# A change to a kernel

A Trainium2 kernel in raw Bass. Each change is traced through the code before it is run; then its result is given, and at the end why.

## The inputs

From the reference program:

~~~python
D_MODEL = 1024
BATCH = 1
SEQ = 512
DEPTH = 2
GRID_W = 64
CTX_LEN = 256
N_MIXERS = 2
RET_HEADS = 4
RET_QK_DIM = D_MODEL // RET_HEADS
RET_V_DIM = 2 * D_MODEL // RET_HEADS
RET_CHUNK = 128
ROPE_BASE = 10000.0
NA_HEADS = 16
NA_HEAD_DIM = D_MODEL // NA_HEADS
NA_MAX_KH = 8
NA_KW = 16
FFN_DIM = 2816
CONV_W = 3
NORM_EPS = 1e-6
kernel_name = "hybrid_retention_natten_convffn_dit"
_drawn_inputs = setup_inputs
def setup_inputs(seed: int = 0) -> dict:
    key = jax.random.key(seed)
    ks = jax.random.split(key, 24)
    f32 = jnp.float32
    n_ret = (DEPTH + 1) // 2
    n_na = DEPTH // 2
    kh = min(NA_MAX_KH, SEQ // GRID_W)
    nrm = lambda k, shape, fan_in: jax.random.normal(k, shape, f32) * fan_in ** -0.5
    hk = RET_HEADS * RET_QK_DIM
    hv = RET_HEADS * RET_V_DIM
    dlog0 = jnp.asarray(np.log(-np.log(1.0 - 2.0 ** (-5.0 - np.arange(RET_HEADS)))).astype(np.float32))
    return {
        "x": jax.random.normal(ks[0], (BATCH, SEQ, D_MODEL), f32),
        "c": jax.random.normal(ks[1], (BATCH, D_MODEL), f32),
        "ctx": jax.random.normal(ks[2], (BATCH, CTX_LEN, D_MODEL), f32),
        "c_ctx": jax.random.normal(ks[3], (D_MODEL,), f32),
        "ada_w": nrm(ks[4], (DEPTH, D_MODEL, 6 * D_MODEL), D_MODEL),
        "ada_b": 0.02 * jax.random.normal(ks[5], (DEPTH, 6 * D_MODEL), f32),
        "norm1_w": 1.0 + 0.02 * jax.random.normal(ks[6], (DEPTH, D_MODEL), f32),
        "norm2_w": 1.0 + 0.02 * jax.random.normal(ks[7], (DEPTH, D_MODEL), f32),
        "ret_w_in": nrm(ks[8], (n_ret, D_MODEL, 2 * hk + 2 * hv), D_MODEL),
        "ret_decay_fwd": dlog0[None] + 0.01 * jax.random.normal(ks[9], (n_ret, RET_HEADS), f32),
        "ret_decay_bwd": dlog0[None] + 0.01 * jax.random.normal(ks[10], (n_ret, RET_HEADS), f32),
        "ret_w_out": nrm(ks[11], (n_ret, hv, D_MODEL), hv),
        "na_w_qkv": nrm(ks[12], (n_na, D_MODEL, 3 * D_MODEL), D_MODEL),
        "na_rpb": 0.02 * jax.random.normal(ks[13], (n_na, NA_HEADS, 2 * kh - 1, 2 * NA_KW - 1), f32),
        "na_w_out": nrm(ks[14], (n_na, D_MODEL, D_MODEL), D_MODEL),
        "ffn_w_up": nrm(ks[15], (DEPTH, D_MODEL, 2 * FFN_DIM), D_MODEL),
        "ffn_conv_w": nrm(ks[16], (DEPTH, CONV_W, 2 * FFN_DIM), CONV_W),
        "ffn_conv_b": 0.02 * jax.random.normal(ks[17], (DEPTH, 2 * FFN_DIM), f32),
        "ffn_w_down": nrm(ks[18], (DEPTH, FFN_DIM, D_MODEL), FFN_DIM),
        "final_norm_w": 1.0 + 0.02 * jax.random.normal(ks[19], (D_MODEL,), f32),
    }
def setup_inputs(seed=0):
    import zlib
    import numpy as np
    out = dict(_drawn_inputs(seed))
    spreads = {}
    factors = {'norm1_w': 2.852,
     'norm2_w': 3.109,
     'na_rpb': 49.229,
     'ffn_conv_b': 3.662,
     'final_norm_w': 7.915}
    for name, (base, spread) in spreads.items():
        noise = np.random.default_rng([zlib.crc32(name.encode()), seed]).standard_normal(out[name].shape)
        drawn = base * np.exp(spread * noise) if base else spread * noise
        out[name] = __import__('jax').numpy.asarray(drawn.astype(out[name].dtype))
    for name, factor in factors.items():
        out[name] = (out[name] * factor).astype(out[name].dtype)
    return out
~~~

## The kernel

This version passes the check below. Parts that the changes do not touch are left out, as marked.

~~~python
from contextlib import ExitStack, contextmanager
import numpy as np
import concourse.bass as bass
from concourse import mybir
F32 = mybir.dt.float32
F32R = mybir.dt.float32r
ALU = mybir.AluOpType
ACT = mybir.ActivationFunctionType
P = 128
D = 1024
KC = D // P
LAT, CTX = 512, 256
# ... lines 13 to 16 left out
VC = RV // P
# ... lines 18 to 34 left out
SMALL = (("cond", 16), ("norm_w", 40), ("ada_b", 96), ("dlog", 8), ("cos_r", 8), ("sin_r", 8),
         ("cos_c", 64), ("sin_c", 64), ("conv", 2 * FC * 8), ("ident", P))
# ... lines 37 to 56 left out
    for (t, base, n), (_, k) in zip(was, steps):
        t.base, t.n = base, n + trips * k
class AccLine:
# ... lines 60 to 66 left out
        before = self.taken[i].now()
        return i, full, (before if began else None), self.taken[i].up()
    def next_at(self, i, counted=True):
        turn, self.turn = self.turn, i
        got = self.next(counted)
        self.turn = turn
        return got
# ... lines 74 to 78 left out
def backbone(nc, x_in, weights, ada_first, ada, cond_rows, small_in, bias_in, masks_in, park, out):
    ctx = ExitStack()
    with ctx:
        def sem(name):
            return ctx.enter_context(nc.semaphore(name))
        def sb(name, shape, dt=F32, stack=ctx):
            return stack.enter_context(nc.sbuf_tensor(name, shape, dt))
# ... lines 86 to 98 left out
        nothing = sb("nothing", [P, 1])
        ones = sb("ones", [P, P])
        ss = sb("ss", [P, TOK])
        S = [sb(f"scratch{i}", [P, 1024 if i == 3 else 896]) for i in range(4)]
# ... lines 103 to 113 left out
        ident = cols["ident"]
# ... lines 115 to 156 left out
        acc = [ctx.enter_context(nc.psum_tensor(f"acc{i}", [P, 2 * LAT], F32)) for i in range(2)]
        o_ps = ctx.enter_context(nc.psum_tensor("o_ps", [P, VC, LAT], F32))
        sums = o_ps[:, 3, 0:2 * TT]
        spread = o_ps[:, 0:2, :].rearrange("p a t -> p (a t)")
        shifts = [o_ps[:, n % 2, 2 * n:2 * n + 2] for n in range(len(PE_SHIFTS))]
        acc_full = sem("acc_full")
        acc_taken = [sem("acc_taken0"), sem("acc_taken1")]
        const_in, masks_loaded = sem("const_in"), sem("masks_loaded")
# ... lines 165 to 170 left out
        shift_made, shift_taken, spread_copied, h_made = sem("shift_made"), sem("shift_taken"), sem("spread_copied"), sem("h_made")
# ... lines 172 to 174 left out
        sq_done, sq_added = sem("sq_done"), sem("sq_added")
        sums_done, root_done, roots_ready, spread_done = sem("sums_done"), sem("root_done"), sem("roots_ready"), sem("spread_done")
# ... lines 177 to 179 left out
        rope_done, qk_hi_done, qk_lo_done = sem("rope_done"), sem("qk_hi_done"), sem("qk_lo_done")
# ... lines 181 to 196 left out
        def value_groups(first):
            a0 = [(4 + j, acc[0][:, j * LAT:(j + 1) * LAT]) for j in range(2)]
            if not first:
                return a0, [], [(t, o_ps[:, t, :]) for t in range(4)]
            return a0, [(j, acc[1][:, j * LAT:(j + 1) * LAT]) for j in range(2)], [(t, o_ps[:, t, :]) for t in (2, 3)]
        def score_place(i, c0, n):
            at = (i % 2) * LAT + c0
            return acc[1][:, at:at + n]
        block = ctx.enter_context(nc.Block())
        @block.sync
        def _(sp):
            sp.dma_start(small[:, :], small_in).then_inc(const_in, 16)
# ... lines 209 to 227 left out
        def _(pool):
            nc.gpsimd.memset(ones[:, :], 1.0).then_inc(set_up, 1)
# ... lines 230 to 253 left out
            load_rel(0, 0)
            load_rel(0, 1)
            pool.wait_ge(masks_loaded, 16)
            pool.wait_ge(set_up, 2 + len(zeros))
            pool.wait_ge(rel_in, rels.up(32))
            make_bias(0)
            make_bias(1)
            with turns(pool, NP - 1, [(rels, 32), (biases, 6), (taken, 8)]) as c:
                pool.wait_ge(bias_done, biases.now())
                load_rel(c + 1, 0)
                load_rel(c + 1, 1)
                pool.wait_ge(rel_in, rels.up(32))
                for hh in range(2):
                    pool.wait_ge(s_taken, taken.up(4) + 1)
                    make_bias(hh)
            pool.wait_ge(npv_done, 2 * NP)
            pool.wait_ge(parked, 16)
            pool.dma_start(x[:, 0:4, 0:LAT], park[:, 0:4, :]).then_inc(x_back[0], 16)
            pool.dma_start(x[:, 4:KC, 0:LAT], park[:, 4:KC, :]).then_inc(x_back[1], 16)
        @block.tensor
        def _(pe):
            A = AccLine()
            chunk, diags = Tally(), Tally()
            squares_added, h_split, p_split, gates_split, act_split = (Tally() for _ in range(5))
            v_split, qk_split = Tally(), Tally()
            slot = [0]
            out_at, out_w, out_tiles = [0], [None], {}
            def open_acc():
                i, _, before, _ = A.next()
                if before is not None:
                    pe.wait_ge(acc_taken[i], before)
                return acc[i]
            def open_at(i):
                _, _, before, _ = A.next_at(i)
                if before is not None:
                    pe.wait_ge(acc_taken[i], before)
                return acc[i]
            def next_chunk(spare=None):
                pe.wait_ge(lo_split, chunk.up())
                if spare is not None:
                    return spare
                i = slot[0]
                slot[0] = 1 - i
                return w_hi[i], w_lo[i]
            def product(tile, w, blocks, hi, lo, parts, ready=None):
                last = len(blocks) - 1
                for n, b in enumerate(blocks):
                    if ready is not None:
                        ready(n)
                    for m, (wt, mv) in enumerate(((w[0], hi), (w[0], lo), (w[1], hi))):
                        for c0, cn, _ in parts:
                            mm = nc.tensor.matmul(tile[:, c0:c0 + cn], wt[:, b * P:(b + 1) * P], mv[:, n, c0:c0 + cn],
                                                  start=(n == 0 and m == 0), stop=(n == last and m == 2))
                mm.then_inc(acc_full, 1)
            def project(hi, lo, parts, ready=None):
                w = next_chunk()
# ... lines 310 to 320 stand in the diff
                if n == 0:
                    pe.wait_ge(spread_copied, 1)
                elif n > 1:
                    pe.wait_ge(shift_taken, n - 1)
                for j in range(KC):
                    mm = nc.tensor.matmul(shifts[n], ada_start[k][:, 1, j * P:(j + 1) * P], silu_c[:, j, :],
                                          start=(j == 0), stop=(j == KC - 1))
                mm.then_inc(shift_made, 1)
            def token_sums(n, width):
                pe.wait_ge(sq_added, squares_added.up(n))
                for t in range(width // P):
                    mm = nc.tensor.matmul(sums[:, 2 * t:2 * t + 2], ss[:, t * P:(t + 1) * P], ones[:, 0:2], start=True, stop=True)
                mm.then_inc(sums_done, 1)
            def spread_roots(parts):
                pe.wait_ge(roots_ready, diags.up())
                for t in range((parts[-1][0] + parts[-1][1]) // P):
# ... lines 337 to 345 stand in the diff
                    mm = nc.tensor.matmul(sums[:, 2 * t:2 * t + 2], ss[:, t * P:(t + 1) * P], ones[:, 0:2],
                                          start=(t == 0), stop=False)
                mm.then_inc(sq_added, 1)
                keep_busy(4)
                pe.wait_ge(sq_done, squares_added.now())
                for t in range(width // P):
                    mm = nc.tensor.matmul(sums[:, 2 * t:2 * t + 2], S[1][:, t * P:(t + 1) * P], ones[:, 0:2],
                                          start=False, stop=(t == width // P - 1))
                mm.then_inc(sums_done, 1)
            def project_two(parts, ready, spare, tiles=None):
                jobs = []
                for j in range(2):
                    w = next_chunk(spare if j else None)
                    jobs.append((open_acc() if tiles is None else open_at(tiles[j]), w))
                for n in range(KC):
                    ready(n)
                    for tile, w in jobs:
                        for m, (wt, mv) in enumerate(((w[0], h_hi), (w[0], h_lo), (w[1], h_hi))):
                            for c0, cn, _ in parts:
                                mm = nc.tensor.matmul(tile[:, c0:c0 + cn], wt[:, n * P:(n + 1) * P], mv[:, n, c0:c0 + cn],
                                                      start=(n == 0 and m == 0), stop=(n == KC - 1 and m == 2))
                        if n == KC - 1:
                            mm.then_inc(acc_full, 1)
            def h_ready(first):
                return lambda n: pe.wait_ge(h_lo_done, first + n + 1)
            def head_front(first):
                if first:
                    ready = h_ready(h_split.now())
                    h_split.up(KC)
                    token_values(True, ready)
                for _ in range(4):
                    project(h_hi, h_lo, PARTS)
                if not first:
                    out_projection()
                    token_values(False, None)
            def token_values(first, ready):
                groups = value_groups(first)
                open_at(0)
                if first:
                    open_at(1)
                for s in range(4):
                    wh, wl = next_chunk()
                    for d in range(2):
                        k, last = 2 * s + d, s == 3 and d == 1
                        if ready is not None:
                            ready(k)
                        for group, full in zip(groups, (acc_full, acc_full, v_full)):
                            for t, tile in group:
                                for m, (hs, ws) in enumerate(((h_hi, wh), (h_lo, wh), (h_hi, wl))):
                                    mm = nc.tensor.matmul(tile, hs[:, k, t * P:(t + 1) * P], ws[:, d * RV:(d + 1) * RV],
                                                          start=(k == 0 and m == 0), stop=(last and m == 2))
# ... lines 397 to 403 stand in the diff
                        shift_row(PE_SHIFTS[2 + s])
            def scores(i):
                _, _, before, _ = A.next_at(1)
                if i == 0:
                    pe.wait_ge(acc_taken[1], before)
                    pe.wait_ge(qk_lo_done, qk_split.up(4))
                elif i > 1:
                    pe.wait_ge(acc_taken[1], before - 1)
                for k0, q0, qn, c0, _, _, _ in BLOCKS[i]:
                    tile = score_place(i, c0, qn)
                    for d in range(2):
                        for m, (kt, q_left) in enumerate(((qk_hi, qk_hi), (qk_hi, qk_lo), (qk_lo, qk_hi))):
                            mm = nc.tensor.matmul(tile, kt[:, d, k0:k0 + P], q_left[:, 2 + d, q0:q0 + qn],
                                                  start=(d == 0 and m == 0), stop=(d == 1 and m == 2))
                mm.then_inc(acc_full, 1)
            def values(i):
                context = i == 6
                pe.wait_ge(p_lo_done, p_split.up())
                for vc in range(VC):
                    tile = acc[0][:, vc * CTX:(vc + 1) * CTX] if context else o_ps[:, vc, :]
                    for n, (_, _, qn, p0, _, _, t) in enumerate(BLOCKS[i]):
                        c0 = t * RV + vc * P
                        for m, (vt, pt) in enumerate(((vg_hi, p_hi), (vg_hi, p_lo), (vg_lo, p_hi))):
                            mm = nc.tensor.matmul(tile, vt[:, c0:c0 + P], pt[i % 2][:, p0:p0 + qn],
                                                  start=((context or i == 0) and n == 0 and m == 0),
                                                  stop=(i >= 5 and n == len(BLOCKS[i]) - 1 and m == 2))
                mm.then_inc(acc_full if context else pv_done, 1)
            def project_at(i, ready=None):
                w = next_chunk()
                product(open_at(i), w, range(KC), h_hi, h_lo, PARTS, ready)
            def head_attention(first):
                if first:
                    project_at(0)
                scores(0)
                scores(1)
# ... lines 439 to 444 stand in the diff
                        scores(i + 2)
                open_at(0)
                values(6)
                project_at(1)
                token_sums(VC, TOK)
                project_at(0, lambda n: spread_roots(PARTS) if n == 3 else None)
                project_at(1)
            def out_projection(final=False):
                if not final:
                    pe.wait_ge(gate_lo, gates_split.up(VC))
                hi = vg_hi[:, :].rearrange("p (k t) -> p k t", k=VC)
                lo = vg_lo[:, :].rearrange("p (k t) -> p k t", k=VC)
                if final:
                    w = next_chunk()
                    tiles = []
                    for n0, n1 in ((0, VC - 1), (VC - 1, VC)):
                        pe.wait_ge(gate_lo, gates_split.up(n1 - n0))
                        for m in range(2):
                            if n0 == 0:
                                tiles.append(open_acc())
                            for n in range(n0, n1):
                                for p, (wt, mv) in enumerate(((w[0], hi), (w[0], lo), (w[1], hi))):
                                    for c0, cn, _ in PARTS:
                                        mm = nc.tensor.matmul(tiles[m][:, c0:c0 + cn], wt[:, (m * VC + n) * P:(m * VC + n + 1) * P],
                                                              mv[:, n, c0:c0 + cn], start=(n == 0 and p == 0),
                                                              stop=(n == VC - 1 and p == 2))
                            if n1 == VC:
                                mm.then_inc(acc_full, 1)
                for _ in range(1 if final else 0, OUT_SLOTS):
                    w = next_chunk()
                    for m in range(2):
                        product(open_acc(), w, range(m * VC, (m + 1) * VC), hi, lo, PARTS)
            def ffn(parts, spare):
                ready = h_ready(h_split.now())
                first = True
                for size in GROUPS:
                    at = act_split.now()
                    def act_ready(n):
                        pe.wait_ge(act_lo_done, at + n + 1)
                    if first:
                        h_split.up(KC)
                        project_two(parts, ready, spare)
                    with turns(pe, size - first, A.steps(2) + [(chunk, 2)]):
                        project(h_hi, h_lo, parts)
                        project(h_hi, h_lo, parts)
                    first = False
                    act_split.up(size)
                    outputs_start(size, parts, act_ready)
                    with turns(pe, 3, A.steps(2) + [(chunk, 2)]):
                        for _ in range(2):
                            w = next_chunk()
                            product(open_acc(), w, range(size), act_hi, act_lo, parts)
            def outputs_start(size, parts, ready):
                jobs = []
                def some(job, n0, n1):
                    tile, w = jobs[job]
# ... lines 501 to 507 left out
                    if n1 == size:
                        mm.then_inc(acc_full, 1)
# ... lines 510 to 518 left out
            def block_scores(i):
                hh, a = divmod(i, QB)
                pe.wait_ge(s_taken, s_left.now() + max(i, 1))
                tile = o_ps[:, 1 + i % 2, :]
# ... lines 523 to 528 left out
            def turn_probs(i):
# ... lines 530 to 532 left out
                for t in range(TILES[a][1] + 2):
                    mm = nc.tensor.transpose(tile[:, t * P:(t + 1) * P], prob[a][:, t * P:(t + 1) * P], ident)
                mm.then_inc(acc_full, 1)
            def pair_values(hh):
# ... lines 537 to 539 left out
                for n, t in enumerate((4, 5, 0, 1, 2, 3)):
                    a0, a1 = (0, QB) if t >= 4 else (max(0, t - 1), min(QB, t + 2))
                    for m, (vt, pt) in enumerate(((nv_hi, pt_hi), (nv_hi, pt_lo), (nv_lo, pt_hi))):
                        mm = nc.tensor.matmul(o_ps[:, 0, a0 * P:a1 * P], vt[:, t, hh, :], pt[:, t, a0 * P:a1 * P],
# ... lines 544 to 547 left out
            def part(job, n0, n1, ready=None):
                tile, w, parts, done, hi, lo = job
                for n in range(n0, n1):
                    if ready is not None:
# ... lines 552 to 558 left out
            def values_or_keys():
                w = next_chunk()
                return open_at(1), w, PARTS, acc_full, h_hi, h_lo
            def queries():
# ... lines 563 to 565 left out
                return o_ps[:, 3, :], next_chunk(), LATENT, q_full, h_hi, h_lo
            def out_tile(m):
                if m == 2:
                    A.next_at(1)
                    return o_ps[:, 3, :]
                if m in (1, 4):
                    A.next_at(m // 4 ^ 1)
                    return acc[m // 4 ^ 1][:, LAT:]
                return open_at(1 if m in (0, 5, 7) else 0)[:, 0:LAT]
            def outputs(count):
                for b in range(out_at[0], out_at[0] + count):
# ... lines 577 to 585 left out
                    if n == NP - 1:
                        mm.then_inc(acc_full, 1)
# ... lines 588 to 590 left out
            def turn_pair_values():
                tile = open_at(0)
                for t in range(TT):
                    mm = nc.tensor.transpose(tile[:, t * P:(t + 1) * P], S[2][:, t * P:(t + 1) * P], ident)
                mm.then_inc(acc_full, 1)
# ... lines 596 to 646 left out
            keep_busy(3)
            spread_roots(PARTS)
            keep_busy(12)
            ffn(PARTS, spare1)
            final_sums(TOK)
            keep_busy(3)
            spread_roots(PARTS)
            keep_busy(12)
# ... lines 655 to 666 left out
            keep_busy(3)
            spread_roots(LATENT)
            keep_busy(8)
            ffn(LATENT, spare3)
            final_sums(LAT)
            keep_busy(3)
            spread_roots(LATENT)
        @block.scalar
        def _(act):
# ... lines 676 to 681 left out
            def split(spare=None):
                r = raw_slot[0]
                raw_slot[0] = 1 - r
                if spare is None:
                    i = slot[0]
                    slot[0] = 1 - i
                act.wait_ge(raw_in[r], raws[r].up(16))
                nc.scalar.activation(w_hi[i][:, :] if spare is None else spare[0], raw[r][:, :], ACT.Copy).then_inc(hi_split, 1)
            def wait_full():
                i, full, _, after = A.next()
                act.wait_ge(acc_full, full)
                return i, acc[i]
            def wait_after():
                i, full, _, after = A.next()
                act.wait_ge(acc_full, full)
                return i, after
            def squares(src, n, width, loaded=None):
                for k in range(n):
                    if loaded is not None and k % 2 == 0:
                        act.wait_ge(loaded[k // 2], 16)
                    if k >= 2:
                        act.wait_ge(sq_added, squares_added.now() + k - 1)
                    nc.scalar.activation(S[k % 2][:, 0:width], src[:, k, 0:width], ACT.Square).then_inc(sq_done, 1)
                squares_added.up(n)
            def root(n, width):
                nc.scalar.activation(nothing[:, :], ones[:, 0:1], ACT.Sqrt)
                act.wait_ge(sums_done, roots.up())
                t = width // P
                nc.scalar.activation(rms[:, 0:t], sums[:, 0:2 * t].rearrange("p (t c) -> p t c", c=2)[:, :, 0],
                                     ACT.Sqrt, bias=EPS, scale=1.0 / n).then_inc(root_done, 1)
# ... lines 712 to 714 left out
            def final_square(i, after, m0, j, width, place=None):
                act.wait_ge(acc_taken[i], after)
                act.wait_ge(sq_added, squares_added.up() - 2)
                xm = x[:, bass.ds(m0 + j, 1), 0:width].rearrange("p a t -> p (a t)")
                nc.scalar.activation(S[j % 2 if place is None else place][:, 0:width], xm, ACT.Square)\
# ... lines 720 to 747 left out
                                                   bias=mod[:, layer, shift + k, c:c + 1])
                    ins.then_inc(h_hi_done, 1)
            def key_hi(j):
                i, tile = wait_full()
                nc.scalar.activation(qk_hi[:, j, LAT:TOK], tile[:, LAT:TOK], ACT.Copy).then_inc(qk_hi_done, 1)
                split()
                act.wait_ge(rope_done, ropes.up())
                nc.scalar.activation(qk_hi[:, j, 0:LAT], S[2][:, 0:LAT], ACT.Copy).then_inc(qk_hi_done, 1)
            def wait_at(i):
                _, full, _, _ = A.next_at(i)
                act.wait_ge(acc_full, full)
                return i, acc[i]
            def value_split():
                act.wait_ge(v_used, v_chunks.up())
                split()
            def take_values(first):
                for group, n in zip(value_groups(first), (0, 1, None)):
                    if group and n is not None:
                        wait_at(n)
                    elif group:
                        act.wait_ge(v_full, v_ends.up())
                    for t, tile in group:
                        nc.scalar.activation(vg_hi[:, t * RV:(t + 1) * RV], tile, ACT.Copy).then_inc(v_hi_done, 1)
            def head_front(first):
                if first:
                    take_values(True)
                    split()
                    decay_tables()
                for j in range(4):
                    key_hi(j)
                if not first:
                    decay_tables()
                    for _ in range(OUT_SLOTS):
                        wait_full()
                        wait_full()
                        split()
                    for _ in range(3):
                        value_split()
                    take_values(False)
            def decay_tables():
                act.wait_ge(dist_ready, dists.up())
                nc.scalar.activation(near[:, :], S[0][:, :], ACT.Exp, scale=head_logs[:, 0:1]).then_inc(decay_exp, 1)
                nc.scalar.activation(S[1][:, :], S[1][:, :], ACT.Exp, scale=head_logs[:, 1:2]).then_inc(decay_exp, 1)
                nc.scalar.activation(far[:, :], dist[:, 0:640], ACT.Exp, scale=head_logs[:, 0:1], bias=head_logs[:, 2:3])\
                  .then_inc(decay_exp, 1)
                act.wait_ge(decay_exp, decays.up())
                decays.up(3)
                nc.scalar.activation(S[0][:, 0:640], dist[:, 0:640], ACT.Exp, scale=head_logs[:, 3:4], bias=head_logs[:, 4:5])\
                  .then_inc(decay_exp, 1)
            def gate(g, i, tile):
                nc.scalar.activation(S[2 + g % 2][:, 0:TOK], tile[:, 0:TOK], ACT.Silu).then_inc(acc_taken[i], 1)
                split()
            def head_attention(first):
                v0 = value_steps.now()
                def decayed(i):
                    _, _, _, after = A.next_at(1)
# ... lines 804 to 814 stand in the diff
                    act.wait_ge(pv_done, v0 + i - 1)
                    decayed(i)
                act.wait_ge(pv_done, value_steps.up(6))
                nc.scalar.activation(vo[:, :, 0:LAT], o_ps[:, :, :], ACT.Copy).then_inc(o_taken, 1)
                i, tile = wait_at(0)
                nc.scalar.activation(vo[:, :, LAT:TOK], tile.rearrange("p (v t) -> p v t", t=CTX), ACT.Copy)\
                  .then_inc(acc_taken[0], 1)
                act.wait_ge(p_lo_done, p_split.up(7))
                act.wait_ge(o_taken, o_left.up())
                act.wait_ge(acc_taken[0], A.taken[0].now())
                squares(vo, VC, TOK)
                gate(1, *wait_at(1))
                root(RV, TOK)
                def gated_hi(g):
                    act.wait_ge(gate_mul, gated_chunks.up())
                    nc.scalar.activation(vg_hi[:, g * TOK:(g + 1) * TOK], vo[:, g, :], ACT.Copy).then_inc(gate_hi, 1)
                gated_hi(0)
                gate(2, *wait_at(0))
                gated_hi(1)
                gated_hi(2)
                gate(3, *wait_at(1))
                gated_hi(3)
                gates_split.up(4)
            def ffn(layer, parts, ends):
                width = parts[-1][0] + parts[-1][1]
                def inner(f, splits):
                    nc.scalar.activation(nothing[:, :], silu_c[:, 0, 0:1], ACT.Silu)
                    for j in range(2):
                        i, tile = wait_full()
                        if j < splits:
                            split()
                        if j == 0:
                            act.wait_ge(conv_done, convs.now() + (layer + 1))
                        for c0, cn, c in parts:
                            ins = nc.scalar.activation(u[j][:, c0 + c + 1:c0 + c + 1 + cn], tile[:, c0:c0 + cn], ACT.Copy)
                        ins.then_inc(acc_taken[i], 1)
                    act.wait_ge(conv_done, convs.now() + (layer + 2))
                    w = width + (len(parts) > 1)
                    nc.scalar.activation(S[2][:, 0:w], S[0][:, 0:w], ACT.Silu).then_inc(silu_done, 1)
                    convs.up(2)
                    act.wait_ge(act_mul, products.up())
                    nc.scalar.activation(act_hi[:, bass.ds(f, 1), 0:width].rearrange("p a t -> p (a t)"),
                                         S[3][:, 0:width], ACT.Copy).then_inc(act_hi_done, 1)
                for n, size in enumerate(GROUPS):
                    if n == 0:
                        inner(0, 1)
                    trips = size - (n == 0)
                    with turns(act, trips, A.steps(2) + [(raws[0], 16), (raws[1], 16), (convs, 2), (products, 1)]) as f:
                        inner(f + 1 if n == 0 else f, 2)
                    last = n == len(GROUPS) - 1
                    for m in range(2):
                        t, after = wait_after()
                        split()
                        if last:
                            final_square(t, after, 0, m, width)
                    pairs = 2 if last else 3
# ... lines 871 to 884 left out
            act.wait_ge(const_in, 16)
# ... lines 886 to 938 left out
            def take_keys(i, hh, full, splits=1):
                if hh == 0:
                    act.wait_ge(acc_full, full)
                for half in range(2):
                    nc.scalar.activation(nk_hi[half * ND:(half + 1) * ND, hh, :], acc[i][hh * ND:(hh + 1) * ND, 0:TOK],
# ... lines 944 to 946 left out
            def take_queries():
                act.wait_ge(q_full, q_tiles.up())
                for hh in range(2):
                    nc.scalar.activation(nq[0:ND, hh, :], o_ps[hh * ND:(hh + 1) * ND, 3, :], ACT.Copy, scale=ND ** -0.5)\
# ... lines 951 to 958 left out
            def pair(c, following):
                exps(0)
                exps(1)
                for i in range(8):
# ... lines 963 to 967 left out
                    if following and i == 5:
                        _, keys_full, _, _ = A.next_at(1)
# ... lines 970 to 977 left out
                nc.scalar.activation(no_hi[:, bass.ds(c, 1), :].rearrange("p a t -> p (a t)"), o_ps[:, 0, :], ACT.Copy)\
# ... lines 979 to 982 left out
            _, keys_full, _, _ = A.next_at(0)
# ... lines 984 to 997 left out
            for m in range(KC):
                t = 1 if m in (0, 1, 2, 5, 7) else 0
                _, full, _, after = A.next_at(t)
                if m == 1:
                    act.wait_ge(acc_full, full + 2)
                    split()
                act.wait_ge(acc_full, full)
# ... lines 1005 to 1014 left out
        def _(dve):
# ... lines 1016 to 1024 left out
            def split(spare=None):
                r = raw_slot[0]
                raw_slot[0] = 1 - r
                if spare is None:
                    i = slot[0]
                    slot[0] = 1 - i
                hi, lo = (w_hi[i][:, :], w_lo[i][:, :]) if spare is None else spare
                dve.wait_ge(hi_split, hi_splits.up())
                nc.vector.tensor_tensor(lo, raw[r][:, :], hi.bitcast(F32), ALU.subtract).then_inc(lo_split, 1)
            def wait_full():
                i, full, _, after = A.next()
                dve.wait_ge(acc_full, full)
                return i, acc[i]
# ... lines 1038 to 1040 left out
            def add_squares(n, width):
                for k in range(n):
# ... lines 1043 to 1045 left out
                    else:
                        dve.wait_ge(sq_added, squares_made.now() - 1)
                        ins = nc.vector.tensor_tensor(ss[:, 0:width], ss[:, 0:width], S[k % 2][:, 0:width], ALU.add)
                    ins.then_inc(sq_added, 1)
            def add_square(j, width):
                dve.wait_ge(sq_done, squares_made.up())
                dve.wait_ge(sq_added, squares_made.now() - 1)
                nc.vector.tensor_tensor(ss[:, 0:width], ss[:, 0:width], S[j][:, 0:width], ALU.add).then_inc(sq_added, 1)
            def one_over(width):
                t = width // P
                dve.wait_ge(root_done, roots.up())
# ... lines 1057 to 1059 left out
            def start_norm():
                own_shift = lambda k: mod[:, 0, k, :]
                def row(k, r, made):
                    place = ada_start[k][:, r, :]
                    step(nc.vector.tensor_tensor_reduce(ada_raw[:, :], place, silu_rows[:, 1, :], 1.0, 0.0, ALU.mult,
                                                        ALU.add, mod_new[:, made, 1:2]))
                    step(nc.vector.tensor_tensor_reduce(place, place, silu_rows[:, 0, :], 1.0, 0.0, ALU.mult, ALU.add,
# ... lines 1067 to 1162 left out
            def add_gated(m, layer, gate, parts):
                i, tile = wait_full()
                for c0, cn, c in parts:
                    xv = x[:, bass.ds(m, 1), c0:c0 + cn].rearrange("p a t -> p (a t)")
                    ins = nc.vector.scalar_tensor_tensor(
                        xv, tile[:, c0:c0 + cn],
                        mod[:, layer, bass.ds(gate + m, 1), c:c + 1].rearrange("p a c -> p (a c)"), xv, ALU.mult, ALU.add)
# ... lines 1170 to 1187 left out
            def rotated(j):
# ... lines 1189 to 1206 left out
                nc.vector.tensor_tensor(qk_lo[:, j, 0:LAT], S[2][:, 0:LAT], qk_hi[:, j, 0:LAT].bitcast(F32), ALU.subtract)\
                  .then_inc(qk_lo_done, 1)
            def wait_at(i):
                _, full, _, _ = A.next_at(i)
                dve.wait_ge(acc_full, full)
                return i, acc[i]
            def value_los(group):
                for t, tile in group:
                    dve.wait_ge(v_hi_done, v_hi_made.up())
                    own = slice(t * RV, (t + 1) * RV)
                    yield nc.vector.tensor_tensor(vg_lo[:, own], tile, vg_hi[:, own].bitcast(F32), ALU.subtract)
            def head_front(hd, first):
                if first:
                    for n, group in enumerate(value_groups(True)):
                        if n < 2:
                            wait_at(n)
                        for made in value_los(group):
                            if n == 2:
                                made.then_inc(v_lo_done, 1)
                        if n < 2:
                            made.then_inc(acc_taken[n], 1)
                    split()
                    start_logs()
                    decay_tables(hd)
                    ada_step(0, S[3])
                    decay_ready()
                for j in range(4):
                    rotated(j)
                    if first:
                        ada_step(1 + j, S[3])
                    elif j % 2 == 0:
                        ada_step(j // 2, S[3])
                if not first:
                    decay_tables(hd)
                    out_projection(3, 2)
                    for s in range(3):
                        split()
                    decay_ready()
            def decay_tables(hd):
                nc.vector.tensor_copy(head_logs[:, :], logs[:, bass.ds(hd, 1), :].rearrange("p a c -> p (a c)"))
                nc.vector.tensor_scalar(S[0][:, :], dist[:, :], 0.0, None, ALU.max)
                nc.vector.tensor_scalar(S[1][:, :], dist[:, :], -1.0, 0.0, ALU.mult, ALU.max).then_inc(dist_ready, 1)
            def decay_ready():
                dve.wait_ge(decay_exp, decays.up(4))
                nc.vector.tensor_tensor(near[:, :], near[:, :], S[1][:, :], ALU.mult)
                step(nc.vector.tensor_tensor(far[:, :], far[:, :], S[0][:, 0:640], ALU.add))
            def head_attention(hd, first):
                def decay(i):
                    wait_at(1)
                    for _, _, qn, p0, table, c0, _ in BLOCKS[i]:
                        ins = nc.vector.scalar_tensor_tensor(S[i % 2][:, p0:p0 + qn], score_place(i, p0, qn), RQK ** -0.5,
                                                             table[:, c0:c0 + qn], ALU.mult, ALU.mult)
                    ins.then_inc(acc_taken[1], 1)
                def decayed_lo(i):
                    dve.wait_ge(p_hi_done, p_hi_made.up())
                    nc.vector.tensor_tensor(p_lo[i % 2][:, :], S[i % 2][:, 0:LAT], p_hi[i % 2][:, :].bitcast(F32),
# ... lines 1263 to 1269 stand in the diff
                    a0, _, rest = value_groups(False)
                    wait_at(0)
                    for made in value_los(a0):
                        pass
                    made.then_inc(acc_taken[0], 1)
                    decay(0)
                    decay(1)
                    for made in value_los(rest):
# ... lines 1278 to 1285 stand in the diff
                    decay(i)
                    decayed_lo(i)
                    if i % 2 == 0:
                        ada_step(4 + i // 2, S[3])
                take_ada(0, hd * 8 + 16, 8)
                A.next_at(0)
                add_squares(VC, TOK)
                def gated(g):
                    step(nc.vector.tensor_tensor(vo[:, g, :], vo[:, g, :], spread[:, 0:TOK], ALU.mult))
                    nc.vector.tensor_tensor(vo[:, g, :], vo[:, g, :], S[2 + g % 2][:, 0:TOK], ALU.mult).then_inc(gate_mul, 1)
                def gated_lo(g):
                    dve.wait_ge(gate_hi, gate_hi_made.up())
                    nc.vector.tensor_tensor(vg_lo[:, g * TOK:(g + 1) * TOK], vo[:, g, :],
                                            vg_hi[:, g * TOK:(g + 1) * TOK].bitcast(F32), ALU.subtract).then_inc(gate_lo, 1)
                A.next_at(1)
                split()
                one_over(TOK)
                rooted()
                own_done()
                gated(0)
                gated(1)
                gated_lo(0)
                for g in range(2, 4):
                    i, _, _, after = A.next_at(g % 2)
                    split()
                    dve.wait_ge(acc_taken[i], after)
                    if g == 2:
                        gated(2)
                        gated_lo(1)
                        gated_lo(2)
                    else:
                        gated(3)
                        gated_lo(3)
            def ffn(layer, parts, with_ada, ends):
                nj = 0
                w_all = parts[-1][0] + parts[-1][1]
                width = TOK + 1 if len(parts) > 1 else LAT
                f0 = 0
                for n, size in enumerate(GROUPS):
                    conds = 2 if n == 0 else 1
                    ups = UP_ADA[n] if with_ada else 0
                    steps = [(hi_splits, 2), (own_steps, 5 + ups * conds), (silus, 1), (act_hi_made, 1)]
                    steps += [(ada_loads, 16 * ups), (ada_made, ups)]
                    def inner(f, splits):
                        step(nc.vector.tensor_copy(taps[:, :], conv[:, layer, bass.ds(f + f0, 1), :].rearrange("p a c -> p (a c)")))
                        for j in range(2):
                            i, _, _, after = A.next()
                            dve.wait_ge(acc_full, A.full.now())
                            if j < splits:
                                split()
                            dve.wait_ge(acc_taken[i], after)
                            tap = lambda t: taps[:, 4 * j + t:4 * j + t + 1]
                            step(nc.vector.tensor_scalar(S[j][:, 0:width], u[j][:, 0:width], tap(0), tap(3), ALU.mult, ALU.add))
                            step(nc.vector.scalar_tensor_tensor(S[j][:, 0:width], u[j][:, 1:1 + width], tap(1), S[j][:, 0:width],
                                                                ALU.mult, ALU.add))
                            nc.vector.scalar_tensor_tensor(S[j][:, 0:width], u[j][:, 2:2 + width], tap(2), S[j][:, 0:width],
                                                           ALU.mult, ALU.add).then_inc(conv_done, 1)
# ... lines 1343 to 1414 left out
            dve.wait_ge(const_in, 16)
# ... lines 1416 to 1429 left out
            def maximum(i):
# ... lines 1431 to 1434 left out
                nc.vector.tensor_tensor_reduce(S[i % 2][:, 0:n], o_ps[:, 1 + i % 2, 0:n], bias[hh][:, MASKS[a], 0:n], 1.0, -3e38,
# ... lines 1436 to 1454 left out
            def take_keys(t, hh, full, splits=1):
                if hh == 0:
                    dve.wait_ge(acc_full, full)
                dve.wait_ge(n_hi_done, n_hi_made.up(2))
                for half in range(2):
                    own = slice(half * ND, (half + 1) * ND)
                    ins = nc.vector.tensor_tensor(nk_lo[own, hh, :], acc[t][hh * ND:(hh + 1) * ND, 0:TOK],
# ... lines 1462 to 1466 left out
            def take_queries():
                dve.wait_ge(q_full, q_tiles.up())
                for hh in range(2):
                    dve.wait_ge(n_hi_done, n_hi_made.up())
                    ins = nc.vector.scalar_tensor_tensor(nq[ND:P, hh, :], o_ps[hh * ND:(hh + 1) * ND, 3, :], ND ** -0.5,
# ... lines 1472 to 1482 left out
            def pair(c, following):
# ... lines 1484 to 1487 left out
                for i in range(8):
# ... lines 1489 to 1493 left out
                    if following:
                        if i == 1:
                            A.next_at(1)
                        if i == 2:
                            split()
                        if i == 5:
                            _, keys_full, _, _ = A.next_at(1)
# ... lines 1501 to 1508 left out
                nc.vector.tensor_tensor(lo, o_ps[:, 0, :], hi.bitcast(F32), ALU.subtract).then_inc(no_taken, 1)
# ... lines 1510 to 1515 left out
            _, keys_full, _, _ = A.next_at(0)
# ... lines 1517 to 1529 left out
            def out_tile(m):
                if m == 2:
                    return 1, o_ps[:, 3, :]
                t = 1 if m in (0, 1, 5, 7) else 0
                return t, acc[t][:, LAT:] if m in (1, 4) else acc[t][:, 0:LAT]
# ... lines 1535 to 1625 left out
def mask_tables():
# ... lines 1627 to 1629 left out
    for first in (0, 16, 48):
        query, key = c + first, k + first - 8
# ... lines 1632 to 1643 left out
def kernel(**inputs):
# ... lines 1645 to 1658 left out
    parts = {
# ... lines 1660 to 1664 left out
        "conv": taps, "ident": np.eye(P, dtype=np.float32),
# ... lines 1666 to 1678 left out
~~~

## The check

Each version is built for the chip and then run in the instruction-level simulator with its race detector on. The run must end, and the outputs must be finite and agree with the reference within bounds. A version can fail by a data race, a semaphore race, a deadlock, NaN or inf, wrong values, a read of memory that it has not written, or a refusal by the build. The simulator fills memory that was never written with NaN and refuses most reads of bytes that still belong to an earlier tile.

## Change 1, to the kernel above

~~~diff
--- before.py
+++ after.py
@@ -310,11 +310,22 @@
                 product(open_acc(), w, range(KC), hi, lo, parts, ready)
             def start():
                 pe.wait_ge(set_up, 1)
+                keep_busy(16, ones[:, :])
+                pe.wait_ge(const_in, 16)
+                for k in range(2, KC):
+                    pe.wait_ge(sq_added, k)
+                    keep_busy(3)
                 token_sums(KC, TOK)
+                keep_busy(4)
+                pe.wait_ge(root_done, 1)
+                keep_busy(4)
                 spread_roots(PARTS)
+                keep_busy(5)
                 pe.wait_ge(cond_done, 1)
                 shift_row(1)
+                keep_busy(4)
                 shift_row(2)
+                keep_busy(12)
             def shift_row(k):
                 n = PE_SHIFTS.index(k)
                 pe.wait_ge(ada_start_in[k], 16)
@@ -337,9 +348,10 @@
                     mm = nc.tensor.matmul(spread[:, t * P:(t + 1) * P], rms[:, t:t + 1].to_broadcast([P, P]), ident,
                                           start=True, stop=True)
                 mm.then_inc(spread_done, 1)
-            def keep_busy(n):
+            def keep_busy(n, what=None, place=None):
+                what = ident if what is None else what
                 for _ in range(n):
-                    nc.tensor.matmul(o_ps[:, 2, 0:P], ident, ident, start=True, stop=True)
+                    nc.tensor.matmul(o_ps[:, 2, 0:P] if place is None else place, what, what, start=True, stop=True)
             def final_sums(width):
                 pe.wait_ge(sq_added, squares_added.up(KC) - 1)
                 for t in range(width // P):
@@ -397,7 +409,9 @@
                             if last and group:
                                 mm.then_inc(full, 1)
                         if first and k == 4:
+                            keep_busy(4, None, o_ps[:, 0, P:2 * P])
                             shift_row(PE_SHIFTS[4])
+                            keep_busy(8, None, o_ps[:, 0, P:2 * P])
                     if s < 3:
                         mm.then_inc(v_used, 1)
                     if first and s < 2:
@@ -439,6 +453,8 @@
                 if not first:
                     project_at(0)
                 pe.wait_ge(v_lo_done, v_split.up(2 if first else 4))
+                if first:
+                    keep_busy(5)
                 for i in range(6):
                     values(i)
                     if i + 2 < 7:
@@ -804,11 +820,13 @@
                     act.wait_ge(acc_taken[1], after)
                     nc.scalar.activation(p_hi[i % 2][:, :], S[i % 2][:, 0:LAT], ACT.Copy).then_inc(p_hi_done, 1)
                 if first:
-                    act.wait_ge(qk_lo_done, 4)
-                    gate(0, *wait_at(0))
+                    _, gate_full, _, _ = A.next_at(0)
                 decayed(0)
                 decayed(1)
-                if not first:
+                if first:
+                    act.wait_ge(acc_full, gate_full)
+                    gate(0, 0, acc[0])
+                else:
                     split()
                     gate(0, *wait_at(0))
                 for i in range(2, 7):
@@ -1263,7 +1281,6 @@
                                             ALU.subtract).then_inc(p_lo_done, 1)
                 if first:
                     A.next_at(0)
-                    split()
                     decay(0)
                     decay(1)
                 else:
@@ -1278,8 +1295,8 @@
                         made.then_inc(v_lo_done, 1)
                 decayed_lo(0)
                 decayed_lo(1)
+                split()
                 if not first:
-                    split()
                     A.next_at(0)
                     split()
                 for i in range(2, 7):
~~~

### Trace

1. Hunks in order.
 - `start()`: warm-up matmuls on `ones` and `ident` into `o_ps[:, 2, 0:P]`; new PE waits on `const_in`, `sq_added` 2..7 and `root_done` 1.
 - `keep_busy`: gains `what` and `place`.
 - `token_values`: at `first and k == 4`, 4 matmuls before and 8 after `shift_row(PE_SHIFTS[4])`, into `o_ps[:, 0, P:2 * P]`, which is bank 0 of `o_ps`.
 - PE `head_attention`: 5 warm-up matmuls into bank 2 before `values(0)`.
 - ACT `head_attention`: in the first head `gate(0)` moves behind `decayed(0)` and `decayed(1)`, and its `qk_lo_done` wait goes.
 - DVE `head_attention`: the first head's `split()` moves behind `decayed_lo(1)`.

2. Operands of the warm-up. `ones` is `[P, P]`, written by `memset(ones[:, :], 1.0).then_inc(set_up, 1)`, and PE waits `set_up` 1 first. `ident` comes from the constant load, and `pe.wait_ge(const_in, 16)` precedes its first use. Both are fp32 SBUF operands with 128 fp32 output columns, 512 bytes inside one bank. Legal and written.

3. Can the new waits in `start()` stall for ever? `add_squares(KC)` gives one `sq_added` increment per k, 8 in all, from DVE alone. The loop waits 2, 3, ..., 7 and `token_sums` then waits 8. PE sends nothing that these squares need. `root_done` reaches 1 when ACT's `root` has seen `sums_done` 1, which `token_sums` has already queued. No cycle.

4. Does bank 2 in `start()` meet a reader? `sums` is `o_ps[:, 3, ...]`, `spread` is banks 0 and 1, and `shifts[n]` is in bank `n % 2`. None of these is in bank 2. The later group `(2, o_ps[:, 2, :])` opens with `start=True` on the same queue, and matmuls complete in program order. Clean.

5. Bank 0 in `token_values`. `shifts[n] = o_ps[:, n % 2, 2 * n:2 * n + 2]`, so:
 - shift 2: bank 0, columns 4 and 5
 - shift 3: bank 1, columns 6 and 7
 - shift 4: bank 0, columns 8 and 9

 The warm-up takes columns 128 to 255 of bank 0. No bytes overlap with any shift. The old spread values there are finished with, since `shift_row` for n=0 waited `spread_copied` 1.

6. Question: can the four matmuls before `shift_row(PE_SHIFTS[4])` meet a read of shift 2? The last wait on takers is in shift 3: `pe.wait_ge(shift_taken, n - 1)` gives 2, covering shifts 0 and 1. The wait for 3 sits inside `shift_row` for n=4, after these four matmuls. `ready(4)` waits for five `h_lo_done` increments and would cover shift 2 if its chunk is 4 or less. The `PE_SHIFTS` tuple is left out, so this half stays open.

7. Question: can the eight matmuls after it meet the read of shift 4? Trip s=2, d=0, k=4. `shift_row` n=4 runs 8 matmuls into `o_ps[:, 0, 8:10]` and ends with `mm.then_inc(shift_made, 1)`. Directly behind it, `keep_busy(8, None, o_ps[:, 0, P:2 * P])` issues eight writes to bank 0 over all 128 partitions, with no wait between. The consumer is released by that `shift_made` increment and reads bank 0 columns 8 and 9 before raising `shift_taken`. Its printed body is left out, but the existence of the handshake shows an engine other than PE reads it, and only ScalarE or VectorE can read PSUM.

 So the read begins once `shift_made` arrives, while the eight fp32 matmuls follow immediately. Neither is ordered before the other: PE does not wait `shift_taken` 5 first, and the reader waits only for the shift. The Trainium skill's PSUM page states that TensorE writing and another engine reading one bank and quadrant at once is an error even at disjoint columns. The passing layout respects that: shifts already have distinct columns, yet alternate banks and wait `shift_taken` at n-1 before the bank is reused. This is an unordered bank conflict.

8. The 5 matmuls before `values(0)`. In the first head `v_lo_done` is waited at 2, one for each of t=2 and t=3, which are DVE's reads of banks 2 and 3. Each follows `v_hi_done`, so ACT's read is over too. `values(0)` then writes bank 2 with `start=True`. Safe.

9. ACT order without `qk_lo_done` 4. `gate(0)` writes `S[2]`, which the rope steps read. `decayed(0)` waits `acc_taken[1]`, raised by `decay(0)`, which waits for `scores(0)`; PE issued those after `pe.wait_ge(qk_lo_done, qk_split.up(4))`, which is 4 here. The dropped wait is therefore held transitively. The line order of `A.next_at`, 0 then 1 then 1, still matches PE's `project_at(0)`, `scores(0)`, `scores(1)`, and `gate_full` keeps the right count.

10. Does the moved DVE `split()` hang? It waits for ACT's `hi_split` from `gate(0)`, which needs `project_at(0)` only. `decayed_lo(0)` and `decayed_lo(1)` need ACT's `decayed(0)` and `decayed(1)`, now ahead of the gate. `values(0)` needs `p_lo_done` 1, available before the split. No cycle. In later heads the sequence split, `A.next_at(0)`, split is unchanged. ACT's overwrite of the weight slot still follows `acc_full` at `gate_full`.

11. Weighing. The reordering in the attention part holds, and no wait is unsatisfiable. Values are not corrupted by byte overlap. The fault is bank 0 at k=4: the eight matmuls behind shift 4 share a bank with its reader and nothing orders them; the four before it may do the same with shift 2. The residual doubt is that the reader's lines are not printed. The forecast is a PSUM bank conflict reported as a data race.

Verdict before the run: it fails with a data race (chance of passing: 24 in 100).

### Result

The version failed with a data race.

~~~text
PsumBankConflict: PSUM bank conflict (core 0): DVE READ(o_ps) and the earlier PE WRITE(o_ps) both use PSUM bank 4, partitions 0-31, and nothing orders them: the earlier instruction is PE instruction #217 and engine DVE is only synchronized with PE instructions through #209.
Prior Instruction I-451 :  PE Matmult out=[dt.float32@o_ps_set+128:[[2048, 128], [1, 128]]] in=[dt.float32@small_set+656:[[784, 128], [1, 128]], dt.float32@small_set+656:[[784, 128], [1, 128]]] start_tensor_calc=True stop_tensor_calc=True tile_size=(128, 128) tile_position=(0, 0) 
Current Instruction I-7295 : DVE TensorScalarPtr wait:S[shift_made]>=5 out=[dt.float32@mod_set+14:[[192, 128], [1, 2]]] in=[dt.float32@o_ps_set+8:[[2048, 128], [1, 2]], dt.float32@small_set+63:[[784, 128], [1, 1]]] op0=AluOpType.add reverse0=False op1=AluOpType.bypass reverse1=False apply_transpose=False is_tensor_scalar_addr=False is_scalar_tensor_tensor=False is_tensor_tensor_scan=False negate_second_output=False  update:S[shift_taken]++1
Prior Instruction Traceback:
  File
~~~

## Trying a fix

Step 7 found this: DVE's read of `o_ps_set+8`, released by `shift_made` 5, meets the write at `o_ps_set+128`. PE #217 is the last of the eight matmuls behind #209, `shift_row`'s releasing matmul. They must precede that release, where bank 0 already takes four.

~~~diff
--- before.py
+++ after.py
@@ -410,7 +410,6 @@
                                 mm.then_inc(full, 1)
                         if first and k == 4:
-                            keep_busy(4, None, o_ps[:, 0, P:2 * P])
+                            keep_busy(12, None, o_ps[:, 0, P:2 * P])
                             shift_row(PE_SHIFTS[4])
-                            keep_busy(8, None, o_ps[:, 0, P:2 * P])
                     if s < 3:
                         mm.then_inc(v_used, 1)
~~~

All twelve warm-up matmuls now precede `shift_made` 5, so the reader of shift 4 is ordered after them. No wait or count changes, hence no new deadlock. The reader of shift 2 remains a risk from step 6; the run reached shift 4 without reporting the four earlier matmuls, so its order is likely held by `ready(4)`. The moved gate and split look sound; a fault hidden later is the residual doubt. Chance of passing: 87 in 100.

The patched version passed the check.

The run confirms that the race is gone and nothing it hid surfaced; the patched version was not run on a chip. The patch cures the fault without a new wait: all twelve matmuls stay, but none fills the stretch behind shift 4. Waiting for `shift_taken` 5 before the trailing eight would also order them, if VectorE's left-out lines let it take shift 4 by then. That `ready(4)` orders shift 2's read remains a guess at left-out lines.

## Why change 1 failed

The rule comes from the message and the Trainium skill's PSUM page: two engines on one bank and quadrant need ordering, even at disjoint columns. The page says such a collision raises an error and colliding readers mostly get wrong data, so a chip is exposed too whenever they overlap (not run). Before the change, the matmuls between shift 4 and the end of `token_values` wrote `acc` and banks 2 and 3 of `o_ps`, not the reader's bank.

The trace in hindsight. The forecast was right, and step 7 decided it; the run confirms VectorE as the reader, which that step could only infer because its body is left out. Step 10 is too narrow where it says that `gate(0)` "needs `project_at(0)` only": on ACT it now stands behind `decayed(0)` and `decayed(1)`, so it also needs `decay(0)` and `decay(1)`. DVE issues both before the moved `split()`, so the conclusion of no cycle holds.

Step 6 stayed open because `PE_SHIFTS` and the shift 2 reader are left out: `shift_row` for n=4 waits `shift_taken` 3 only after the leading matmuls. The patched version keeps that access, with twelve matmuls instead of four, and the simulator accepts it; the chip case is not settled by that.

To carry over. When filler matmuls are added around a PSUM handshake, check their bank against every reader that an earlier increment has released and that PE does not yet know to be done. Even at disjoint columns of one bank and quadrant, the write and the read need an order: the write stands before the matmul whose increment releases the reader, or PE waits, directly or through other waits, for the read to be done. A filler in a bank that no such reader uses needs neither.
